# A change to a kernel

A Trainium2 kernel in raw Bass. Each change is traced through the code before it is run; then its result is given, and at the end why.

## The inputs

From the reference program:

~~~python
D_MODEL = 1024
BATCH = 1
SEQ = 1024
DEPTH = 1
CHUNK = 64
N_META = 16
BLOCK = 128
HEAD_DIM = 64
SWA_WINDOW = 128
SWA_WIN_CHUNKS = SWA_WINDOW // CHUNK
SWA_Q_HEADS = 8
SWA_KV_HEADS = 2
SWA_GROUP = SWA_Q_HEADS // SWA_KV_HEADS
SWA_WIDTH = SWA_Q_HEADS * HEAD_DIM
SWA_KV_WIDTH = SWA_KV_HEADS * HEAD_DIM
FOX_HEADS = 8
FOX_WIDTH = FOX_HEADS * HEAD_DIM
RMS_EPS = 1e-6
ATTN_SCALE = HEAD_DIM ** -0.5
NEG_INF = -1e30
IN_SPLITS = (SWA_WIDTH, SWA_KV_WIDTH, SWA_KV_WIDTH, SWA_WIDTH,
             FOX_WIDTH, FOX_WIDTH, FOX_WIDTH, FOX_WIDTH, FOX_HEADS,
             D_MODEL, D_MODEL)
D_IN = sum(IN_SPLITS)
kernel_name = "hybrid_swa_sink_fox_gated_block"
_drawn_inputs = setup_inputs
def setup_inputs(seed: int = 0) -> dict:
    key = jax.random.key(seed)
    ks = jax.random.split(key, 12)
    f32 = jnp.float32
    x = jax.random.normal(ks[0], (BATCH, SEQ, D_MODEL), f32)
    meta_tokens = jax.random.normal(ks[1], (N_META, D_MODEL), f32)
    g_pre = 1.0 + 0.1 * jax.random.normal(ks[2], (DEPTH, D_MODEL), f32)
    w_in = jax.random.normal(ks[3], (DEPTH, D_MODEL, D_IN), f32) * D_MODEL ** -0.5
    b_forget = 3.0 + 0.5 * jax.random.normal(ks[4], (DEPTH, FOX_HEADS), f32)
    b_gate = 0.1 * jax.random.normal(ks[5], (DEPTH, 2, D_MODEL), f32)
    sinks = 0.5 * jax.random.normal(ks[6], (DEPTH, SWA_KV_HEADS, SWA_GROUP), f32)
    w_up_swa = jax.random.normal(ks[7], (DEPTH, SWA_WIDTH, D_MODEL), f32) * SWA_WIDTH ** -0.5
    w_up_fox = jax.random.normal(ks[8], (DEPTH, FOX_WIDTH, D_MODEL), f32) * FOX_WIDTH ** -0.5
    w_out = jax.random.normal(ks[9], (DEPTH, D_MODEL, D_MODEL), f32) * D_MODEL ** -0.5
    g_post = 1.0 + 0.1 * jax.random.normal(ks[10], (DEPTH, D_MODEL), f32)
    return {"x": x, "meta_tokens": meta_tokens, "g_pre": g_pre, "w_in": w_in,
            "b_forget": b_forget, "b_gate": b_gate, "sinks": sinks,
            "w_up_swa": w_up_swa, "w_up_fox": w_up_fox, "w_out": w_out, "g_post": g_post}
def setup_inputs(seed=0):
    import zlib
    import numpy as np
    out = dict(_drawn_inputs(seed))
    spreads = {}
    factors = {}
    for name, (base, spread) in spreads.items():
        noise = np.random.default_rng([zlib.crc32(name.encode()), seed]).standard_normal(out[name].shape)
        drawn = base * np.exp(spread * noise) if base else spread * noise
        out[name] = __import__('jax').numpy.asarray(drawn.astype(out[name].dtype))
    for name, factor in factors.items():
        out[name] = (out[name] * factor).astype(out[name].dtype)
    return out
~~~

## The kernel

This version passes the check below. Parts that the changes do not touch are left out, as marked.

~~~python
from contextlib import ExitStack
import numpy as np
import concourse.bass as bass
from concourse import mybir
F32 = mybir.dt.float32
F32R = mybir.dt.float32r
BF16 = mybir.dt.bfloat16
ALU = mybir.AluOpType
ACT = mybir.ActivationFunctionType
P = 128
D_MODEL = 1024
SEQ = 1024
N_META = 16
LENGTH = SEQ + N_META
HEAD = 64
HEADS = 8
CHUNK = 64
KT = D_MODEL // P
HK = KT // 2
NQ = SEQ // P
NK = NQ + 1
BANK = 512
EPS = 1e-6
SCALE = HEAD ** -0.5
MASK = -1e30
BIG = 3e38
PAIRS = 4
W_SWA = N_META + CHUNK + P
# ... lines 29 to 34 left out
TOKENS = [(0, N_META + 2 * P)] + [(N_META + 2 * P * x, 2 * P) for x in range(1, 4)]
PLAIN = [("f", 0), ("ks", 0), ("kf", 0), ("vs", 0), ("vf", 0), ("kf", 1), ("vf", 1), ("kf", 2), ("vf", 2), ("vf", 3),
         ("kf", 3)]
COUPLES = ([(("qf", x), ("qf", x + 1)) for x in (0, 2)] + [(("qs", x), ("qs", x + 1)) for x in (0, 2)]
           + [(("zs", x), ("zs", x + 1)) for x in (0, 2)] + [(("zf", x), ("zf", x + 1)) for x in (0, 2)]
           + [((b, x), (b, x + 1)) for b in ("ga", "gf") for x in (0, 2, 4, 6)])
N_COUPLES = len(COUPLES)
# ... lines 42 to 49 left out
MAX_BANK, MAX_RING = 6, 2
MAX_START, MAX_PER_HEAD = 13, 11
S_BANKS, MS_BANKS, Y_BANKS, Y_SWA_BANK = (6, 7, 4), (0, 5), (1, 2), 3
# ... lines 53 to 58 stand in the diff
AGAIN_RING = 3
def steepness(hh):
    return 2.0 ** -hh
def plain_steps():
    number = {name: e for e, name in enumerate(PLAIN)}
    steps, count = [], {"chunk": 0, "group": 0, "act": 0, "dve": 0, "stage": 0, "high": 0, "plain": 0}
    def chunk(e, c):
        kind, j = PLAIN[e]
        st = dict(kind="project", name=PLAIN[e], entry=e, c=c, t0=TOKENS[c][0], w=TOKENS[c][1], k=count["chunk"])
# ... lines 68 to 70 left out
        st = dict(kind="drain", ch=ch)
# ... lines 72 to 88 left out
        return dict(kind="values", entry=e, name=PLAIN[e], groups=groups)
# ... lines 90 to 93 left out
    steps.append(dict(kind="u_square", n=0))
# ... lines 95 to 119 left out
    turn = 0
# ... lines 121 to 166 left out
        for y, (t, x, c0, w, last) in enumerate(todo):
# ... lines 168 to 171 left out
def pieces_of(t):
    n = t + 1
    k = -(-(N_META + P * n) // BANK)
    per = sorted(n // k + (1 if x < n % k else 0) for x in range(k))
    out, at = [], 0
    for x, c in enumerate(per):
        w = P * c + (N_META if x == 0 else 0)
        out.append((at, w))
        at += w
    return out
def key_tile(q, i):
    r0 = max(BANK * q, P * i - N_META if i else 0)
    w = BANK * (q + 1) - r0
    keys = min(P, LENGTH - P * i)
    shift = r0 - (P * i - N_META)
    masked = min(P - shift, w) if shift < P else 0
    return r0, w, keys, masked, shift
def attention_steps():
    steps = []
    def score(i):
        return item("score", i)
    def trans(i):
        return item("trans", i)
    def item(kind, i):
        return dict(kind=kind, i=i, j=i // NQ, t=i % NQ)
# ... lines 197 to 214 stand in the diff
        if u:
            pj, pq, pi = units[u - 1]
            steps.append(dict(kind="values", j=pj, q=pq, i=pi, u=u - 1, first=pi == 0, last=pi == 4 * pq + 4))
        if slot:
            steps.append(item("exp", next_item))
            unnormed = next_item
# ... lines 221 to 253 stand in the diff
            st["who"] = "dve" if st["kind"] == "score" or st["kind"] == "trans" and st["i"] % 2 else "act"
            st["ms"] = len(uses)
            count[st["who"]] += 1
            uses.append((st["who"], count[st["who"]]))
        if st["kind"] == "split_y":
            st["n"] = splits
            splits += 1
    return steps, uses, units
# ... lines 262 to 265 left out
    steps, pairs = [], {}
    for n, (d, b, c) in enumerate(order):
        steps.append(dict(kind="up", d=d, b=b, c=c, n=n))
# ... lines 269 to 277 left out
        steps.append(dict(kind="out", n=n))
    return steps, {x: n for n, x in enumerate(order)}, pairs
def build(nc, x, meta_tokens, g_pre, w_in, b_forget, b_gate, sinks, w_up_swa, w_up_fox, w_out, g_post,
# ... lines 281 to 283 left out
    at = {x: i for i, x in enumerate(prods)}
    maxima, n_maxima = maxima_steps()
    steps_c, ms_uses, units = attention_steps()
# ... lines 287 to 297 left out
    zd = nc.dram_tensor("z_dram", (2 * PAIRS, P, SEQ), F32).ap()
    gd = nc.dram_tensor("g_dram", (2, KT, P, SEQ), F32).ap()
    max_dram = nc.dram_tensor("max_dram", (HEADS, NQ, P), F32).ap()
    windows = nc.dram_tensor("k_windows", (2, P, NQ, W_SWA), F32).ap()
    with ExitStack() as ctx:
        def sb(name, shape, dt=F32, on=ctx):
            return on.enter_context(nc.sbuf_tensor(name, shape, dt))
# ... lines 305 to 309 left out
        const = sb("const", [P, 2 * P + W_SWA], BF16)
        first_alibi = sb("first_alibi", [P, W_SWA], BF16)
        half_bg = sb("half_bg", [P, 2, KT])
        stat = sb("stat", [P, 10, NQ + 1])
        sink = sb("sink", [P, HEADS])
        neg_sink = sb("neg_sink", [P, HEADS])
# ... lines 316 to 324 stand in the diff
        max_rows = sb("max_rows", [2 * NQ, 2, P])
        ph1 = ExitStack()
        uA_hi = sb("uA_hi", [P, KT, HALF], F32R, on=ph1)
# ... lines 328 to 336 left out
        f_x = sb("f_x", [HEADS, LENGTH], on=early)
        f_e = sb("f_e", [HEADS, LENGTH], on=early)
        f_ones = sb("f_ones", [HEADS, LENGTH], on=early)
        neg_c_rows = sb("neg_c_rows", [HEADS, LENGTH], on=early)
# ... lines 341 to 371 left out
        ph2 = ExitStack()
        QA, QB, KA, KB, VF = [None] * 2, [None] * 2, [None] * 2, [None] * 2, [None] * 2
        def query_tiles(n):
            QA[n] = sb(f"QA{n}", [P, 2, SEQ], F32R, on=ph2)
            QB[n] = sb(f"QB{n}", [P, 2, SEQ], F32R, on=ph2)
        def key_tiles(n):
            KA[n] = sb(f"KA{n}", [P, 2, LENGTH], F32R, on=ph2)
            KB[n] = sb(f"KB{n}", [P, 2, LENGTH], F32R, on=ph2)
        key_tiles(0)
        VF[1] = sb("VF1", [P, NK, P], on=ph2)
        p_fox = sb("p_fox", [P, PT_RING, BANK], on=ph2)
        sb("gap", [P, 64], on=ph2)
        y = sb("y", [P, 2 * PAIRS, SEQ], on=ph2)
        query_tiles(0)
        v_a = sb("v_a", [P, NQ, P], on=ph2)
        v_b = sb("v_b", [P, NQ, P], on=ph2)
        VF[0] = sb("VF0", [P, NK, P], on=ph2)
        sb("gap1", [P, 896], on=ph2)
# ... lines 390 to 400 stand in the diff
        ph2.close()
        ph3 = ExitStack()
        m_lo = sb("m_lo", [P, KT, SEQ], F32R, on=ph3)
# ... lines 404 to 406 left out
        y_hi = sb("y_hi", [P, 2 * PAIRS, SEQ], F32R, on=before_out)
# ... lines 408 to 438 left out
        alibi = const[:, 2 * P:]
# ... lines 440 to 479 left out
        product_done = sem("product_done")
# ... lines 481 to 488 left out
        max_stored = sem("max_stored")
# ... lines 490 to 496 left out
        halves_ready = sems("halves_ready", 2)
        z_loaded = sems("z_loaded", 2 * PAIRS)
        ms_filled = sem("ms_filled")
# ... lines 500 to 503 left out
        swa_rec = sem("swa_rec")
        swa_normed = sem("swa_normed")
        swa_valued = sem("swa_valued")
        swa_y = sem("swa_y")
        tile_done = sem("tile_done")
# ... lines 509 to 512 left out
        fox_y = sem("fox_y")
        y_hi_ready = sem("y_hi_ready")
        y_split = sem("y_split")
# ... lines 516 to 553 left out
        for e, (kind, j) in enumerate(PLAIN):
# ... lines 555 to 562 left out
        for st in steps_a:
# ... lines 564 to 570 left out
        for st in steps_a:
# ... lines 572 to 586 left out
        def u_group(low, n, half):
            if n <= 4:
                c0, r = (0, N_META) if n == 0 else (N_META + (n - 1) * P, P)
                return (uA_lo if low else uA_hi)[:, HK * half:HK * half + HK, c0:c0 + r]
            c0 = (n - 5) * P
# ... lines 592 to 608 left out
        def op_source(p, name):
            if name[0] == "S":
                return s_sum[:, int(name[1]) - 1]
            slot = raw[:, 2 * (p % 2) + (0 if name[1] == "1" else 1)]
# ... lines 613 to 666 left out
        for st in steps_c:
            if st["kind"] == "fin":
                fin_n[st["j"], st["q"]] = len(fin_n) + 1
        Y_SPLITS = sum(1 for st in steps_c if st["kind"] == "split_y")
        FOX_LOADS = 12
        MAX_LOADS = 4
        ITEMS = PAIRS * NQ
# ... lines 674 to 679 left out
        for st in steps_a:
# ... lines 681 to 690 left out
        trans_ms = {st["i"]: st["ms"] for st in steps_c if st["kind"] == "trans"}
        den_ms = {2 * st["j"] + st["q"]: st["ms"] for st in steps_c if st["kind"] == "den"}
        acc_free, acc_total = {}, 0
        for st in steps_c:
# ... lines 695 to 713 left out
        def prep_waits(engine, i):
# ... lines 715 to 717 left out
            elif i >= OPS:
                engine.wait_ge(product_done, i - OPS + 1)
            if name[0] == "S":
                engine.wait_ge(sums_ready, 4 * p + {"S1": 1, "S2": 2, "S3": 3, "S4": 4}[name])
            else:
                engine.wait_ge(*couple_target[p, 0 if name[1] == "1" else 1])
        def store_halves(queue, n, who, before):
            for x in range(2):
                cols = slice(x * BANK, (x + 1) * BANK)
                queue.wait_ge(result_ready[who], before + x + 1)
                queue.dma_start(out_v[n][:, cols], result[:, n % 2, cols]).then_inc(out_stored[n % 2], 16)
        def natural(n):
            return PS[:, 2 * (n % 4):2 * (n % 4) + 2, :].rearrange("p a b -> p (a b)")
        def load_queries_fox(queue, j):
            n, done = j % 2, fox_loaded[j]
            q_hi, q_lo = (qd[PAIRS + j, x] for x in range(2))
            for half in (Q0, Q1):
                queue.dma_start(QA[n][half].bitcast(F32),
                                q_hi.rearrange("(g r) t -> r g t", g=2)).then_inc(done, 16)
            for h, half in enumerate((Q0, Q1)):
                queue.dma_start(QB[n][half, h, :].bitcast(F32), q_lo[half]).then_inc(done, 16)
            for h, row in enumerate((HEAD, 0)):
                queue.dma_start(QB[n][row:row + 1, h, :].bitcast(F32),
                                max_dram[2 * j + h].rearrange("(o t) q -> o (t q)", o=1)).then_inc(done, 16)
        def load_keys_fox(queue, j):
            n, done = j % 2, fox_loaded[j]
            k_hi, k_lo = (kd[1 + j, x] for x in range(2))
            for half, src in ((Q0, k_hi), (Q1, k_lo)):
                queue.dma_start(KA[n][half].bitcast(F32),
                                src.rearrange("(g r) t -> r g t", g=2)).then_inc(done, 16)
            for h, half in enumerate((Q0, Q1)):
                queue.dma_start(KB[n][half, h, :].bitcast(F32), k_hi[half]).then_inc(done, 16)
        def load_values(queue, j):
            n, done = j % 2, fox_loaded[j]
            queue.dma_start(VF[n][:, 0:NQ, :], vd[1 + j, 0:SEQ].rearrange("(i p) d -> p i d", p=P)).then_inc(done, 16)
            queue.dma_start(VF[n][0:N_META, NQ, :], vd[1 + j, SEQ:LENGTH]).then_inc(done, 16)
        @block.sync
        def _(sp):
# ... lines 756 to 763 left out
            def load_couple(p):
                if p < 2:
                    sp.wait_ge(w_ready, 9 + 2 * p)
                else:
                    sp.wait_ge(op_ready, at[p - 2, "A22"] + 1)
# ... lines 769 to 773 left out
            def load_x(n):
                if n == 0:
                    sp.dma_start(x_all[0:N_META, 0, :], meta_tokens).then_inc(x_loaded[0], 16)
                else:
                    sp.dma_start(x_all[:, n, :], x_v[n - 1]).then_inc(x_loaded[n], 16)
            def load_queries(j, half):
                cols = slice(half * BANK, (half + 1) * BANK)
                q_hi, q_lo = (qd[j, x].rearrange("(g r) t -> r g t", g=2)[:, :, cols] for x in range(2))
                sp.dma_start(QAs[Q0, :, cols].bitcast(F32), q_hi).then_inc(q_swa_loaded[half], 16)
                sp.dma_start(QAs[Q1, :, cols].bitcast(F32), q_hi).then_inc(q_swa_loaded[half], 16)
                sp.dma_start(QBs[Q0, :, cols].bitcast(F32), q_lo).then_inc(q_swa_loaded[half], 16)
            def load_maxima(head):
                if head:
                    sp.wait_ge(max_scored, n_maxima // HEADS * head)
                    sp.wait_ge(max_reduced, n_maxima // HEADS * head)
# ... lines 789 to 800 left out
            def load_up(d):
                if d >= UP_SLOTS:
                    sp.wait_ge(up_done, max(up_number[d - UP_SLOTS, b, c] for b in range(2) for c in range(2)) + 1)
                cols = slice(d * P, (d + 1) * P)
                slot = up_raw[d % UP_SLOTS]
                for g in range(2):
                    sp.dma_start(slot[g * HEAD:(g + 1) * HEAD, 0:PAIRS, :],
                                 wus_v[g][:, :, cols]).then_inc(up_loaded[d % UP_SLOTS], 16)
                sp.dma_start(slot[:, PAIRS:KT, :], wuf_v[:, :, cols]).then_inc(up_loaded[d % UP_SLOTS], 16)
            def load_tanh(m):
                if m >= 4:
                    sp.wait_ge(m_ready, m - 3)
                d, c = m // 2, m % 2
                sp.dma_start(tanh_g[:, m % 4, :, :], gd[:, d, :, c * BANK:(c + 1) * BANK].rearrange("b p t -> p b t")
                             ).then_inc(tanh_loaded[m % 4], 16)
            with nc.allow_non_contiguous_dma(reason="small constants"):
# ... lines 817 to 832 left out
                for st in steps_a:
# ... lines 834 to 849 left out
                    elif st["kind"] == "values":
                        kind, j = st["name"]
                        v = vd[0 if kind == "vs" else 1 + j]
                        for g in st["groups"]:
# ... lines 854 to 856 left out
                            if len(tiles) == 1:
                                sp.dma_start(v[SEQ:LENGTH], src[0:N_META, 0:P]).then_inc(staged_a[n % SLOTS_A], 16)
# ... lines 859 to 868 left out
                for i, (p, name) in enumerate(prods):
# ... lines 870 to 873 left out
                    if i == 12:
                        stage_a_stored(sp, count_a["stage"])
                        for x in range(2):
# ... lines 877 to 880 left out
                            for dst, what in ((windows[x][:, :, A_ROWS:], real),
# ... lines 882 to 884 left out
                                sp.dma_start(dst, what).then_inc(windows_stored, 16)
                    if i in results:
                        r = results[i]
                        cols = slice(r["half"] * BANK, (r["half"] + 1) * BANK)
# ... lines 889 to 891 left out
                        if kind[0] == "q":
                            q = qd[j + (0 if kind == "qs" else PAIRS)]
                            sp.dma_start(q[0][:, cols], stage_b[:, s, :].bitcast(F32)).then_inc(staged_b[s], 16)
                            s = (r["use"] + 1) % SLOTS_B
                            dst = q[1][:, cols]
                        elif kind[0] == "z":
                            dst = zd[j + (0 if kind == "zs" else PAIRS)][:, cols]
                        else:
                            dst = gd[0 if kind == "ga" else 1, j][:, cols]
                        sp.dma_start(dst, stage_b[:, s, :].bitcast(F32)).then_inc(staged_b[s], 16)
                    if i - 1 in turns:
                        j = turns[i - 1]
# ... lines 904 to 957 stand in the diff
                sp.wait_ge(ms_filled, den_ms[2 * PAIRS - 2] + 1)
# ... lines 959 to 968 stand in the diff
                for d in range(2, KT):
                    load_tanh(2 * d)
                    load_tanh(2 * d + 1)
                    if d + 1 < KT:
                        load_up(d + 1)
# ... lines 974 to 983 left out
        def _(pool):
# ... lines 985 to 989 left out
            def split_up(d):
# ... lines 991 to 994 left out
            for st in steps_a:
                kind = st["kind"]
                if kind == "split_w":
# ... lines 998 to 1000 left out
                    if PLAIN[e][0] == "f":
                        cols = slice(0, HEADS)
                        nc.gpsimd.tensor_tensor(w_forget[:, :, F_LOW:F_LOW + HEADS], raw[:, s, :, cols],
                                                w_forget[:, :, cols].bitcast(F32),
# ... lines 1005 to 1019 left out
            for i in range(len(prods)):
                if i + OPS < len(prods):
                    prep_low(i + OPS)
# ... lines 1023 to 1029 stand in the diff
                                            ALU.mult).then_inc(swa_normed, 1)
                elif kind == "values":
                    j, q, i, u = st["j"], st["q"], st["i"], st["u"]
                    f = 2 * j + q
                    r0, w, keys, masked, shift = key_tile(q, i)
                    c0 = r0 - BANK * q
                    if i == 0 and f >= 2:
                        pool.wait_ge(ms_filled, den_ms[f - 2] + 1)
                    if q == 1 and i == 0:
                        continue
                    for h in range(2):
                        n = 2 * u + h
                        dst = acc[0:keys, f % 2, h, c0:c0 + w]
# ... lines 1043 to 1053 left out
            for st in steps_d:
# ... lines 1055 to 1063 left out
                elif kind == "out" and st["n"] < NQ - 1:
                    n = st["n"]
                    pool.wait_ge(again_loaded[n], 16)
                    for x in range(1 if n < NQ - 2 else 2):
                        cols = slice(0, D_MODEL) if n < NQ - 2 else slice(x * BANK, (x + 1) * BANK)
# ... lines 1069 to 1073 left out
        def _(act):
# ... lines 1075 to 1078 left out
            def split_up(d):
# ... lines 1080 to 1090 left out
            for st in steps_a:
# ... lines 1092 to 1123 left out
                elif kind == "forget" and st["t"] == 0:
# ... lines 1125 to 1127 left out
                    nc.scalar.activation(f_e[:, :], f_e[:, :], ACT.Ln, bias=1.0).then_inc(f_back, 1)
# ... lines 1129 to 1152 left out
            for i, (p, name) in enumerate(prods):
                if name == "A11":
# ... lines 1155 to 1157 left out
                    if p >= 2:
                        act.wait_ge(folded, fold_n[p - 2, "A12"])
                    act.wait_ge(product_done, i + 1)
                    nc.scalar.activation(e1[:, p % 2, :], product(p, name), ACT.Copy).then_inc(e1_ready, 1)
                if i in results:
# ... lines 1163 to 1171 left out
                    else:
                        b = 0 if kind == "ga" else 1
                        nc.scalar.activation(dst.bitcast(F32), src, ACT.Tanh, scale=0.5,
                                             bias=half_bg[:, b, r["j"]:r["j"] + 1]).then_inc(consumed, 1)
                if i in turns:
                    j = turns[i]
                    act.wait_ge(max_turned, j + 1)
                    if j >= 2:
                        act.wait_ge(max_stored, 16 * (j - 1))
# ... lines 1181 to 1184 left out
            for st in steps_c:
                kind = st["kind"]
                if kind == "tile":
                    j, q, i, u = st["j"], st["q"], st["i"], st["u"]
                    r0, w, keys, masked, shift = key_tile(q, i)
                    for h in range(2):
                        n = 2 * u + h
                        act.wait_ge(tile_done, n + 1)
                        if n >= PT_RING:
                            act.wait_ge(fox_valued, (n - PT_RING) // 2 + 1)
                            act.wait_ge(acc_done, acc_free[n - PT_RING])
                        nc.scalar.activation(p_fox[0:keys, n % PT_RING, 0:w],
                                             PS[0:keys, S_BANKS[n % S_RING], 0:w], ACT.Exp,
# ... lines 1198 to 1209 stand in the diff
                elif kind == "trans" and st["who"] == "act":
                    i = st["i"]
                    act.wait_ge(ms_filled, st["ms"] + 1)
# ... lines 1213 to 1216 left out
                elif kind == "den":
# ... lines 1218 to 1220 left out
                    act.wait_ge(ms_filled, st["ms"] + 1)
                    nc.scalar.activation(den_row[:, :], PS[:, MS_BANKS[st["ms"] % 2], :],
                                         ACT.Copy).then_inc(ms_freed["act"], 1)
                elif kind == "split_y":
                    s, cols = st["s"], slice(BANK * st["c0"], BANK * st["c1"])
                    act.wait_ge(fox_valued, PER * (PAIRS - 1))
# ... lines 1227 to 1232 stand in the diff
                    split_up(st["d"])
            for st in steps_d:
                kind = st["kind"]
                if kind == "split_up":
# ... lines 1237 to 1239 left out
                    split_up(st["d"])
# ... lines 1241 to 1271 left out
        def _(dve):
            chain = [0]
            def link(ins):
                chain[0] += 1
                ins.then_inc(dve_chain, 1)
                dve.wait_ge(dve_chain, chain[0])
# ... lines 1278 to 1282 left out
            def weight_sums(p, part):
                if part == 0:
                    for x in range(2):
                        dve.wait_ge(*couple_target[p, x])
                    if p:
                        dve.wait_ge(op_ready, at[p - 1, "S4"] + 1)
# ... lines 1289 to 1307 left out
            for st in steps_a:
# ... lines 1309 to 1374 left out
                elif kind == "forget" and st["t"] == 0:
# ... lines 1376 to 1379 left out
                    nc.vector.tensor_copy(first_alibi[:, 0:N_META], alibi[:, 0:N_META]).then_inc(cleared, 1)
                    nc.vector.memset(first_alibi[:, N_META:A_ROWS], MASK).then_inc(cleared, 1)
                    nc.vector.tensor_copy(first_alibi[:, A_ROWS:], alibi[:, A_ROWS:]).then_inc(cleared, 1)
# ... lines 1383 to 1392 left out
                elif kind == "t_val":
# ... lines 1394 to 1411 left out
                    ins = nc.vector.tensor_tensor(v, a, b, op)
# ... lines 1413 to 1451 left out
            for i, (p, name) in enumerate(prods):
                if p == N_COUPLES - 1 and name in ("A12", "S3"):
                    dve.wait_ge(product_done, i)
                    for h, part in ((0, Q1), (1, Q0)):
                        if name == "A12":
                            nc.vector.memset(QB[0][part, h, :].bitcast(F32), 0.0).then_inc(halves_ready[0], 1)
# ... lines 1458 to 1462 left out
                elif (p, name) == (N_COUPLES - 1, "S4"):
                    dve.wait_ge(product_done, i)
                    for h, part in ((0, Q1), (1, Q0)):
                        nc.vector.memset(QB[1][part, h, :].bitcast(F32), 0.0).then_inc(halves_ready[1], 1)
                if name == "S2":
                    if p == 0:
                        stage_a_stored(dve, count_a["stage"])
                    if p:
                        dve.wait_ge(folded, fold_n[p - 1, "S4"])
                    dve.wait_ge(e1_ready, p + 1)
                    dve.wait_ge(product_done, i + 1)
                    nc.vector.tensor_tensor(u2[:, :], e1[:, p % 2, :], product(p, name), ALU.add).then_inc(folded, 1)
                elif name == "S3":
                    dve.wait_ge(folded, fold_n[p, "U2"])
                    dve.wait_ge(product_done, i + 1)
                    nc.vector.tensor_tensor(u3[:, :], u2[:, :], product(p, name), ALU.add).then_inc(folded, 1)
                r = results.get(i)
                if r:
                    if r["before"]:
                        dve.wait_ge(*freed_by(r["before"]))
                    dve.wait_ge(product_done, i + 1)
                    if name != "A12":
                        dve.wait_ge(folded, fold_n[p, "U4" if name == "S4" else "U3"])
# ... lines 1486 to 1510 left out
                elif kind[0] == "z":
                    dst = stage_b[:, n % SLOTS_B, :].bitcast(F32)
                    dve.wait_ge(consumed, r["consumed"])
                    nc.vector.scalar_tensor_tensor(out=dst, in0=dst, scalar=1.0, in1=src, op0=ALU.add,
# ... lines 1515 to 1539 stand in the diff
                                                       PS[:, MS_BANKS[st["ms"] % 2], g * W_SWA:(g + 1) * W_SWA],
                                                       bias, -steepness(hh), neg_sink[:, hh:hh + 1], ALU.add, ALU.min,
# ... lines 1542 to 1551 stand in the diff
                    dve.wait_ge(ms_filled, st["ms"] + 1)
                    if i >= PSWA_RING:
                        dve.wait_ge(swa_valued, i - PSWA_RING + 1)
                    nc.vector.tensor_copy(p_t[:, i % PSWA_RING, :], PS[:, MS_BANKS[st["ms"] % 2], :]
                                          ).then_inc(ms_freed["dve"], 1)
                elif kind == "pv_swa":
                    i, j, t = st["i"], st["j"], st["t"]
                    tok = slice(t * P, (t + 1) * P)
                    dve.wait_ge(z_loaded[j], 16)
                    dve.wait_ge(swa_valued, i + 1)
                    nc.vector.scalar_tensor_tensor(out=y[:, j, tok], in0=PS[:, Y_SWA_BANK, 0:P],
                                                   scalar=0.5, in1=y[:, j, tok], op0=ALU.mult,
                                                   op1=ALU.mult).then_inc(swa_y, 1)
                elif kind == "rec":
                    f, c = 2 * st["j"] + st["q"], st["c"]
                    cols = slice(P * c, P * (c + 1))
                    dve.wait_ge(ms_freed["act"], ms_uses[den_ms[f]][1])
                    nc.vector.reciprocal(den_row[:, cols], den_row[:, cols]).then_inc(rec_done, 1)
                elif kind == "fin":
# ... lines 1571 to 1574 left out
                    dve.wait_ge(z_loaded[PAIRS + j], 16)
# ... lines 1576 to 1579 left out
                elif kind == "split_y":
                    s, cols = st["s"], slice(BANK * st["c0"], BANK * st["c1"])
                    dve.wait_ge(y_hi_ready, st["n"] + 1)
                    nc.vector.tensor_tensor(y_lo[:, s, cols], y[:, s, cols], y_hi[:, s, cols].bitcast(F32),
                                            ALU.subtract).then_inc(y_split, 1)
            for st in steps_d:
# ... lines 1586 to 1607 left out
                elif kind == "out":
# ... lines 1609 to 1622 left out
                    for x in range(1 if n < NQ - 2 else 2):
                        cols = slice(0, D_MODEL) if n < NQ - 2 else slice(x * BANK, (x + 1) * BANK)
# ... lines 1625 to 1627 left out
                    if n == NQ - 1:
                        dve.wait_ge(again_loaded[n], 16)
                        for x in range(2):
                            cols = slice(x * BANK, (x + 1) * BANK)
# ... lines 1632 to 1636 left out
        def _(pe):
# ... lines 1638 to 1701 left out
            for i, (p, name) in enumerate(prods):
# ... lines 1703 to 1717 left out
                ins.then_inc(product_done, 1)
# ... lines 1719 to 1723 left out
                for st in maxima.get(i, []):
                    head, t, n, w, c0 = st["head"], st["t"], st["n"], st["w"], st["c0"]
# ... lines 1726 to 1737 left out
            for st in steps_c:
                kind = st["kind"]
                if kind == "score":
# ... lines 1741 to 1753 left out
                    ins.then_inc(ms_filled, 1)
                elif kind == "tile":
# ... lines 1756 to 1759 left out
                    if u == 0:
                        pe.wait_ge(max_reduced, n_maxima)
                        pe.wait_ge(max_copied, PAIRS)
                        pe.wait_ge(folded, fold_n[N_COUPLES - 1, "U2"])
# ... lines 1764 to 1766 left out
                    for h in range(2):
# ... lines 1768 to 1773 left out
                        if not masked:
                            ins.then_inc(tile_done, 1)
                    if masked:
                        for h in range(2):
                            pe.matmul(PS[0:keys, S_BANKS[(2 * u + h) % S_RING], 0:masked], causal[:, 0:keys],
                                      ident_b[:, shift:shift + masked], start=False, stop=True).then_inc(tile_done, 1)
                elif kind == "values":
# ... lines 1781 to 1783 left out
                    c0 = r0 - BANK * q
# ... lines 1785 to 1788 left out
                    for h in range(2):
                        x = 2 * u + h
                        pe.wait_ge(fox_exp, x + 1)
                        ins = pe.matmul(PS[h * HEAD:(h + 1) * HEAD, Y_BANKS[f % 2], c0:c0 + w],
# ... lines 1793 to 1795 left out
                elif kind == "den":
# ... lines 1797 to 1802 left out
                    ins.then_inc(ms_filled, 1)
                elif kind == "trans":
                    i, k = st["i"], st["ms"]
                    pe.wait_ge(swa_normed, i + 1)
                    ms_wait(pe, k)
# ... lines 1808 to 1814 stand in the diff
                    i, t = st["i"], st["t"]
                    who, v = ms_uses[trans_ms[i]]
                    pe.wait_ge(ms_freed[who], v)
                    if i == 0:
                        pe.wait_ge(folded, n_fold)
                    else:
                        pe.wait_ge(swa_y, i)
# ... lines 1822 to 1828 left out
            for st in steps_d:
                kind = st["kind"]
                if kind == "up":
                    d, b, c = st["d"], st["b"], st["c"]
                    s = d % UP_SLOTS
# ... lines 1834 to 1840 stand in the diff
                        pe.wait_ge(fox_exp, 2 * len(units))
                        pe.wait_ge(fox_y, 2 * PAIRS if b else 2 * PAIRS - 1)
                        pe.wait_ge(swa_y, ITEMS)
# ... lines 1844 to 1850 left out
                elif kind == "out":
# ... lines 1852 to 1860 left out
                    for k, half in order:
# ... lines 1862 to 1864 left out
                        cols = slice(half * BANK, (half + 1) * BANK)
# ... lines 1866 to 1875 left out
def constants():
# ... lines 1877 to 1887 left out
    alibi = np.where(ok[:, None, :], -slopes[None, :, None] * dist[:, None, :], MASK)
# ... lines 1889 to 1906 left out
~~~

## The check

Each version is built for the chip and then run in the instruction-level simulator with its race detector on. The run must end, and the outputs must be finite and agree with the reference within bounds. A version can fail by a data race, a semaphore race, a deadlock, NaN or inf, wrong values, a read of memory that it has not written, or a refusal by the build. The simulator fills memory that was never written with NaN and refuses most reads of bytes that still belong to an earlier tile. The race detector takes semaphore waits and drains, with what follows from them, as order. Queue order serves between TensorE's matmuls and transposes, except in the row-tile case below; on another engine it does not order a compute instruction's write after an earlier compute instruction's read, whatever the distance. It also counts as data races, when nothing orders them, two engines on one PSUM bank and 32-partition quadrant, reads included; two matmuls from different row tiles of one tiling mode into one bank and quadrant; and two Pool instructions in which different Q7 cores both read or both write the same 16 partitions, the cores being counted from each operand's start partition. A wait on an engine's compute instruction covers its earlier compute instructions. Most reads of SBUF or PSUM bytes last written under another tensor's name are refused, padding included.

## Change 1, to the kernel above

~~~diff
--- before.py
+++ after.py
@@ -53,6 +53,7 @@
 S_RING = len(S_BANKS)
 PT_RING = 6
 PSWA_RING = 2
+PROB_RING = 3
 UP_BANK = {(0, 0, 0): 0, (0, 0, 1): 1, (0, 1, 0): 2, (0, 1, 1): 3, (1, 0, 0): 7, (1, 0, 1): 5, (1, 1, 0): 4,
            (1, 1, 1): 6}
 UP_SLOTS = 3
@@ -197,18 +198,23 @@
     ITEMS = PAIRS * NQ
     units = [(j, q, i) for j in range(PAIRS) for q in range(2) for i in range(4 * q + 5)]
     per = len(units) // PAIRS
-    spread = per * (PAIRS - 1) - 1
-    next_item, unnormed, untransposed, unvalued = 0, None, None, None
+    spread = len(units) - 8
+    next_item, unnormed, normed, untransposed, unvalued = 0, None, None, None, None
     closing = []
     for u, (j, q, i) in enumerate(units):
         first, last = i == 0, i == 4 * q + 4
         x = u % per
-        if x == 0 and j + 1 < PAIRS:
-            steps.append(dict(kind="load_fox", j=j + 1))
         steps.append(dict(kind="tile", j=j, q=q, i=i, u=u, first=first, last=last))
+        if j + 1 < PAIRS:
+            for turn, what in ((1, "load_queries"), (2, "load_z"), (3, "load_keys"), (5, "load_values")):
+                if x == turn:
+                    steps.append(dict(kind=what, j=j + 1, u=u))
+        if (j, x) in ((0, 7), (0, 9)):
+            steps.append(dict(kind="load_up", d=(x - 7) // 2, u=u))
+        untransposed, normed = normed, unnormed
         if unnormed is not None:
             steps.append(item("norm", unnormed))
-            untransposed, unnormed = unnormed, None
+            unnormed = None
         slot = next_item < ITEMS and (u + 1) * ITEMS // spread > u * ITEMS // spread
         if slot:
             steps.append(score(next_item))
@@ -221,33 +227,32 @@
             next_item += 1
         if closing and closing[0][0] <= u:
             steps += closing.pop(0)[1]
-        if untransposed is not None:
-            if unvalued is not None:
-                steps.append(item("pv_swa", unvalued))
-            steps.append(trans(untransposed))
-            unvalued, untransposed = untransposed, None
-        elif unvalued is not None and not slot:
+        if unvalued is not None:
             steps.append(item("pv_swa", unvalued))
             unvalued = None
+        if untransposed is not None:
+            steps.append(trans(untransposed))
+            unvalued = untransposed
         if last:
             closing.append((u + 2, [dict(kind="den", j=j, q=q)]))
             closing.append((u + 3, [dict(kind="rec", j=j, q=q, c=c) for c in range(2)]))
             closing.append((u + 4, [dict(kind="rec", j=j, q=q, c=c) for c in (2, 3)] + [dict(kind="fin", j=j, q=q)]))
-        if j == PAIRS - 1 and x in (1, 3, 5, 7, 9, 11):
-            steps.append(dict(kind="split_y", s=x // 2, c0=0, c1=2))
-        if j == PAIRS - 1 and x >= 12:
-            steps.append(dict(kind="split_y", s=x // 2, c0=0, c1=2) if x == 12 else
-                         dict(kind="split_y", s=7, c0=0, c1=1))
-        if j == PAIRS - 1 and x == 4:
-            steps.append(dict(kind="split_up", d=0))
-        if j == PAIRS - 1 and x == 8:
-            steps.append(dict(kind="split_up", d=1))
+        if j == PAIRS - 1:
+            turn = {1: 0, 3: 1, 5: 2, 7: PAIRS + 2, 9: PAIRS - 1, 10: PAIRS, 11: PAIRS + 1}
+            if x in turn:
+                steps.append(dict(kind="split_y", s=turn[x], c0=0, c1=2))
+            if x == 12:
+                steps.append(dict(kind="split_y", s=2 * PAIRS - 1, c0=0, c1=1))
+            if x == 4:
+                steps.append(dict(kind="split_up", d=0))
+            if x == 8:
+                steps.append(dict(kind="split_up", d=1))
     j, q, i = units[-1]
     steps.append(dict(kind="values", j=j, q=q, i=i, u=len(units) - 1, first=False, last=True))
     for _, extra in closing:
         steps += extra
-    steps.append(dict(kind="split_y", s=7, c0=1, c1=2))
-    assert next_item == ITEMS and unvalued is None and unnormed is None
+    steps.append(dict(kind="split_y", s=2 * PAIRS - 1, c0=1, c1=2))
+    assert next_item == ITEMS and unvalued is None and unnormed is None and untransposed is None and normed is None
     uses, count, splits = [], {"dve": 0, "act": 0}, 0
     for st in steps:
         if st["kind"] in ("score", "trans", "den"):
@@ -316,9 +321,9 @@
         bf = sb("bf", [HEADS, 1])
         neg_c_col = sb("neg_c_col", [P, NK, HEADS])
         q_scale = sb("q_scale", [P, PAIRS + 1])
-        neg_max = sb("neg_max", [P, 2, 2])
-        den = sb("den", [P, 2, 2])
-        rec = sb("rec", [P, 2, 2])
+        neg_max = sb("neg_max", [P, PROB_RING, 2])
+        den = sb("den", [P, PROB_RING, 2])
+        rec = sb("rec", [P, PROB_RING, 2])
         piece_max = sb("piece_max", [P, 3])
         neg_max_fox = sb("neg_max_fox", [P, 2, 2, NQ])
         neg_max_r = sb("neg_max_r", [P, 2, 2 * NQ], F32R)
@@ -390,11 +395,11 @@
         query_tiles(1)
         key_tiles(1)
         acc = sb("acc", [P, 2, 2, BANK], on=ph2)
-        probs = sb("probs", [P, 2, 2, W_SWA + 1], on=ph2)
+        probs = sb("probs", [P, PROB_RING, 2, W_SWA + 1], on=ph2)
         p_t = sb("p_t", [P, PSWA_RING, BANK], on=ph2)
         den_row = sb("den_row", [P, BANK], on=ph2)
         far_alibi = sb("far_alibi", [P, 2, W_SWA], on=ph2)
-        sb("gap2", [P, 6360], on=ph2)
+        sb("gap2", [P, 5942], on=ph2)
         QAs = sb("QAs", [P, 2, SEQ], F32R, on=ph2)
         QBs = sb("QBs", [P, 2, SEQ], F32R, on=ph2)
         kk_s = sb("kk_s", [P, 2, NQ, W_SWA], F32R, on=ph2)
@@ -904,54 +909,65 @@
                         sp.wait_ge(max_copied, j + 1)
                         sp.dma_start(max_dram[2 * j:2 * j + 2].rearrange("h t q -> (h t) q"),
                                      max_rows[:, j % 2, :]).then_inc(max_stored, 16)
-                    if i == at[N_COUPLES - 1, "A11"]:
+                    if i == MAX_START + MAX_PER_HEAD * (HEADS - 1) + 7:
                         sp.wait_ge(max_reduced, n_maxima)
                         sp.wait_ge(max_scored, n_maxima)
                         sp.wait_ge(windows_stored, 16 * 8)
                         for x, rows_ in enumerate((Q0, Q1)):
                             sp.dma_start(kk_s[rows_].bitcast(F32), windows[x].rearrange(
                                 "(g r) t w -> r g t w", g=2)).then_inc(swa_loaded, 16)
-                    elif (p, name) == (N_COUPLES - 1, "S2"):
+                    elif (p, name) == (N_COUPLES - 2, "S4"):
                         stage_b_stored(sp, Q_USES)
                         sp.wait_ge(op_ready, len(prods))
-                        for half in range(2):
-                            load_queries(0, half)
+                        load_queries(0, 0)
+                    elif (p, name) == (N_COUPLES - 1, "S2"):
+                        sp.wait_ge(product_done, i + 1)
+                        load_values(sp, 0)
                     elif (p, name) == (N_COUPLES - 1, "S1"):
-                        sp.wait_ge(product_done, at[p, "S2"] + 1)
+                        sp.wait_ge(product_done, i + 1)
+                        sp.wait_ge(halves_ready[0], 2)
+                        sp.wait_ge(max_stored, 16 * PAIRS)
+                        load_queries_fox(sp, 0)
+                    elif (p, name) == (N_COUPLES - 1, "A12"):
+                        load_keys_fox(sp, 0)
                         sp.dma_start(v_a[0:A_ROWS, 0, :], vd[0, 0:A_ROWS]).then_inc(swa_loaded, 16)
                         sp.dma_start(v_a[0:N_META, 1:, :], vd[0, 0:N_META].rearrange("p (o d) -> p o d", o=1)
                                      .to_broadcast([N_META, NQ - 1, P])).then_inc(swa_loaded, 16)
                         tokens = vd[0, N_META:].rearrange("(t p) d -> p t d", p=P)
                         sp.dma_start(v_a[N_META:A_ROWS, 1:, :], tokens[CHUNK:, 0:NQ - 1, :]).then_inc(swa_loaded, 16)
                         sp.dma_start(v_b[:, :, :], tokens).then_inc(swa_loaded, 16)
-                        sp.wait_ge(halves_ready[0], 2)
-                        sp.wait_ge(max_stored, 16 * PAIRS)
-                        load_queries_fox(sp, 0)
-                    elif (p, name) == (N_COUPLES - 1, "A12"):
-                        sp.wait_ge(product_done, i + 1)
-                        load_keys_fox(sp, 0)
-                        load_values(sp, 0)
+                def load_z(j):
+                    for slot in (j, PAIRS + j):
+                        sp.dma_start(y[:, slot, :], zd[slot]).then_inc(z_loaded[slot], 16)
                 stage_b_stored(sp, N_USES)
                 sp.wait_ge(product_done, len(prods))
                 sp.wait_ge(consumed, consumed_n)
-                for s in range(2 * PAIRS):
-                    slot = (s % 2) * PAIRS + s // 2
-                    sp.dma_start(y[:, slot, :], zd[slot]).then_inc(z_loaded[slot], 16)
+                load_z(0)
+                load_queries(0, 1)
                 sp.wait_ge(folded, n_fold)
                 for st in steps_c:
-                    if st["kind"] == "load_fox":
+                    kind = st["kind"]
+                    if kind == "load_queries":
                         j = st["j"]
+                        sp.wait_ge(tile_done, 2 * st["u"])
                         if j >= 2:
                             sp.wait_ge(fox_valued, PER * (j - 1))
                         else:
                             sp.wait_ge(halves_ready[1], 2)
                         load_queries_fox(sp, j)
-                        load_keys_fox(sp, j)
-                        load_values(sp, j)
-                        if j == 1:
-                            for d in range(2):
-                                load_up(d)
-                    elif st["kind"] == "score" and st["t"] % 4 == 3 and st["j"] + 1 < PAIRS:
+                    elif kind == "load_z":
+                        sp.wait_ge(tile_done, 2 * st["u"])
+                        load_z(st["j"])
+                    elif kind == "load_keys":
+                        sp.wait_ge(tile_done, 2 * st["u"])
+                        load_keys_fox(sp, st["j"])
+                    elif kind == "load_values":
+                        sp.wait_ge(tile_done, 2 * st["u"])
+                        load_values(sp, st["j"])
+                    elif kind == "load_up":
+                        sp.wait_ge(tile_done, 2 * st["u"])
+                        load_up(st["d"])
+                    elif kind == "score" and st["t"] % 4 == 3 and st["j"] + 1 < PAIRS:
                         sp.wait_ge(ms_filled, st["ms"] + 1)
                         load_queries(st["j"] + 1, st["t"] // 4)
                 sp.wait_ge(tile_done, 2 * len(units))
@@ -959,10 +975,9 @@
                 load_tanh(0)
                 sp.wait_ge(swa_valued, ITEMS)
                 sp.wait_ge(ms_filled, den_ms[2 * PAIRS - 1] + 1)
-                load_tanh(1)
-                load_tanh(2)
+                for m in range(1, 4):
+                    load_tanh(m)
                 sp.wait_ge(fox_y, 2 * PAIRS)
-                load_tanh(3)
                 load_up(2)
                 for k in range(HK):
                     sp.dma_start(wo_raw[:, k, :], wo_v[:, k, :]).then_inc(wo_loaded[k], 16)
@@ -1023,7 +1038,7 @@
             for st in steps_c:
                 kind = st["kind"]
                 if kind == "norm":
-                    i, b = st["i"], st["i"] % 2
+                    i, b = st["i"], st["i"] % PROB_RING
                     pool.wait_ge(swa_rec, i + 1)
                     scale = rec[:, b, :].rearrange("p (h o) -> p h o", o=1).to_broadcast([P, 2, W_SWA])
                     nc.gpsimd.tensor_tensor(probs[:, b, :, 0:W_SWA], probs[:, b, :, 0:W_SWA], scale,
@@ -1198,12 +1213,12 @@
                                              bias=neg_c_col[0:keys, i, 2 * j + h:2 * j + h + 1],
                                              scale=1.0).then_inc(fox_exp, 1)
                 elif kind == "exp":
-                    i, b = st["i"], st["i"] % 2
+                    i, b = st["i"], st["i"] % PROB_RING
                     act.wait_ge(swa_max, i + 1)
                     act.wait_ge(ms_freed["dve"], ms_uses[score_ms[i]][1])
                     act.wait_ge(swa_sink, i + 1)
-                    if i >= 2:
-                        act.wait_ge(swa_rec, i - 1)
+                    if i >= PROB_RING:
+                        act.wait_ge(swa_rec, i - PROB_RING + 1)
                     for g in range(2):
                         nc.scalar.activation(probs[:, b, g, :], probs[:, b, g, :], ACT.Exp, bias=neg_max[:, b, g:g + 1],
                                              scale=-1.0, accum_out=den[:, b, g:g + 1]).then_inc(swa_exp, 1)
@@ -1227,6 +1242,8 @@
                     if s < PAIRS:
                         act.wait_ge(swa_y, NQ * (s + 1))
                     else:
+                        if s < PAIRS + 2:
+                            act.wait_ge(swa_y, ITEMS)
                         act.wait_ge(fox_y, fin_n[s - PAIRS, st["c1"] - 1])
                     nc.scalar.activation(y_hi[:, s, cols], y[:, s, cols], ACT.Copy).then_inc(y_hi_ready, 1)
                 elif kind == "split_up":
@@ -1515,25 +1532,26 @@
                                                    op1=ALU.mult).then_inc(finished, 1)
             for st in steps_c:
                 kind = st["kind"]
-                if kind == "load_fox" and st["j"] == 1:
+                if kind == "load_z" and st["j"] == 1:
                     dve.wait_ge(product_done, len(prods))
                     for h, part in ((0, Q1), (1, Q0)):
                         nc.vector.memset(KB[1][part, h, :].bitcast(F32), 1.0).then_inc(halves_cleared, 1)
                 elif kind == "score":
-                    i, b = st["i"], st["i"] % 2
+                    i, b, a = st["i"], st["i"] % PROB_RING, st["i"] % 2
                     dve.wait_ge(ms_filled, st["ms"] + 1)
                     if i == 0:
                         for x in range(2):
                             link(nc.vector.tensor_copy(far_alibi[:, x, :], alibi))
                     if i >= 2:
-                        dve.wait_ge(ms_filled, trans_ms[i - 2] + 1)
                         dve.wait_ge(ms_freed["dve"], ms_uses[score_ms[i - 2]][1])
+                    if i >= PROB_RING:
+                        dve.wait_ge(ms_filled, trans_ms[i - PROB_RING] + 1)
                     if st["t"]:
-                        link(nc.vector.tensor_scalar(far_alibi[:, b, 0:N_META], alibi[:, 0:N_META],
+                        link(nc.vector.tensor_scalar(far_alibi[:, a, 0:N_META], alibi[:, 0:N_META],
                                                      -0.5 * P * st["t"], None, ALU.add))
                     nc.vector.tensor_copy(probs[:, b, :, W_SWA:], neg_sink[:, :].rearrange(
                         "p (g c) -> p g c", g=2)[:, :, st["j"]:st["j"] + 1]).then_inc(swa_sink, 1)
-                    bias = far_alibi[:, b, :] if st["t"] else first_alibi[:, :]
+                    bias = far_alibi[:, a, :] if st["t"] else first_alibi[:, :]
                     for g in range(2):
                         hh = st["j"] + PAIRS * g
                         nc.vector.tensor_tensor_reduce(probs[:, b, g, 0:W_SWA],
@@ -1542,10 +1560,10 @@
                                                        neg_max[:, b, g:g + 1]
                                                        ).then_inc(ms_freed["dve"] if g else swa_max, 1)
                 elif kind == "norm":
-                    i, b = st["i"], st["i"] % 2
+                    i, b = st["i"], st["i"] % PROB_RING
                     dve.wait_ge(swa_exp, 2 * (i + 1))
-                    if i >= 2:
-                        dve.wait_ge(swa_normed, i - 1)
+                    if i >= PROB_RING:
+                        dve.wait_ge(swa_normed, i - PROB_RING + 1)
                     nc.vector.reciprocal(rec[:, b, :], den[:, b, :]).then_inc(swa_rec, 1)
                 elif kind == "trans" and st["who"] == "dve":
                     i = st["i"]
@@ -1808,7 +1826,7 @@
                     for x, cols in enumerate((slice(0, A_ROWS), slice(A_ROWS, W_SWA))):
                         for g in range(2):
                             ins = pe.transpose(PS[0:cols.stop - cols.start, MS_BANKS[k % 2],
-                                                  (2 * x + g) * P:(2 * x + g + 1) * P], probs[:, i % 2, g, cols],
+                                                  (2 * x + g) * P:(2 * x + g + 1) * P], probs[:, i % PROB_RING, g, cols],
                                                ident[:, :])
                     ins.then_inc(ms_filled, 1)
                 elif kind == "pv_swa":
@@ -1834,7 +1852,7 @@
                     tok = slice(c * BANK, (c + 1) * BANK)
                     pe.wait_ge(up_ready, d + 1)
                     if d < 2:
-                        pe.wait_ge(y_split, (4, Y_SPLITS - 1 + c)[b])
+                        pe.wait_ge(y_split, (Y_SPLITS - 1, Y_SPLITS - 1 + c)[b])
                         for n in (len(ms_uses) - 2, len(ms_uses) - 1):
                             who, v = ms_uses[n]
                             pe.wait_ge(ms_freed[who], v)
~~~

### Trace

**Step 1. Hunks in order.**
- `PROB_RING = 3` is new.
- `attention_steps`: `spread` goes to `len(units) - 8`. The transpose moves one unit later, loads become separate steps, and the `split_y` order changes.
- `neg_max`, `den`, `rec` and `probs` gain a third slot. `gap2` drops from 6360 to 5942.
- SP: `kk_s`, `QAs`, `VF[0]`, `v_a/v_b`, z and fox loads move. The tanh waits change.
- Pool, ACT, DVE and PE: `i % 2` becomes `i % PROB_RING`. `far_alibi` keeps two slots through `a`.
- ACT `split_y` gains `swa_y, ITEMS`.
- PE: the `y_split` target for b=0 goes from 4 to `Y_SPLITS - 1`.

**Step 2. The schedule by hand.** There are 4 × 14 = 56 units, so `spread` = 48. Slots fall where (u+1)·32//48 rises: u = 1, 2, 4, 5, 7, 8, … Item 2k is scored at 3k+1 and item 2k+1 at 3k+2.
- u=1: score 0, exp 0.
- u=2: norm 0, score 1, exp 1.
- u=3: norm 1, trans 0.
- u=4: score 2, exp 2, pv 0, trans 1.
- u=5: norm 2, score 3, exp 3, pv 1.
- Middle, item 16: score 25, norm 26, trans 27, pv 28.
- Last, item 31: score 47, norm 48, trans 49, pv 50.

`unvalued` is emptied before it is set again, so no item is lost. The final assertion holds.

**Step 3. Is each slot of `probs` free when reused?** Score 3 at u=5 writes slot 0, whose last reader is trans 0 at u=3. DVE waits `ms_filled, trans_ms[i - PROB_RING] + 1`. For score 2k at 3k+1, trans 2k−3 stands at 3k−2. For score 2k+1 at 3k+2, trans 2k−2 stands at 3k. Both precede the score on PE, so there is order and no cycle. That transpose waited `swa_normed`, which follows `swa_rec` and `swa_exp`, so ACT's read of `neg_max` and of the sink column is covered too.

**Step 4. `den`, `rec`, `far_alibi` and `p_t`.** ACT's exp i waits `swa_rec, i - 2`, so reciprocal i−3 has read `den`. DVE's norm i waits `swa_normed, i - 2`, so Pool has read `rec` of i−3. `far_alibi[:, a]` is reused after two items, and DVE waits on the `ms_freed["dve"]` value of score i−2, whose last increment follows its read. `p_t` keeps two slots and waits `swa_valued, i - PSWA_RING + 1`. Trans i comes at s+2 and pv i−2 at s, so nothing stalls.

**Step 5. Can the MS banks or bank 3 deadlock?** The first uses are score 0, score 1, trans 0, score 2, trans 1, score 3, trans 2, score 4. Use k needs use k−2 freed. Score 2 (use 3) needs score 1, and trans 1 (use 4) needs trans 0, freed by ACT at u=3. Each freeing step stands earlier in the same list. `pv_swa` waits `swa_y, i`, which DVE gives in the previous pv step. `ms_uses` is numbered from the new list, so the counts follow.

**Step 6. Fox loads.** Queries issue 6 DMAs, keys 4, values 2: 12 = `FOX_LOADS`. For j=2 the queries step is at u=15. SP waits `tile_done` 30 and `fox_valued` 14, both met by tile 14 and the values of unit 13, which PE issues during u=14. Keys and values come later on SP, after that wait, so `KA[0]`, `KB[0]` and `VF[0]` are no longer read. For j=1, `halves_ready[1]` comes from the product loop. The `KB[1]` memset moves to u=2, covers the other halves from the DMA, and precedes tile 14.

**Step 7. z loads.** `load_z(0)` fills slots 0 and 4 before `steps_c`; `load_z(1)` runs at u=2. DVE pv 8 is at u=16 and waits `z_loaded[1]`. All eight slots are still loaded once.

**Step 8. End of the product loop.** `load_keys_fox` loses its explicit `product_done, i + 1` at A12. The store of A12's result stands before it in the same SP iteration, and that result follows DVE's wait on the same product; the store's wait itself is left out. `VF[0]` now goes after S2. In bytes after `KA[0]`: `v_a` 4096 + `v_b` 4096 + `VF0` 4608 + `gap1` 3584 = 16384, the size of one 8 × 512 float32 operand. This fits the old code's rule that `v_a` was safe after S2. `QAs` takes its `op_ready, len(prods)` wait along. Whether SP, held there at (14, S4), starves the staging slots rests on `SLOTS_B` and `OPS`, which are left out.

**Step 9. Space.** A slot of `probs` is 2 × 209 × 4 = 1672 bytes, and 418 × 4 = 1672 leaves `gap2`, so `QAs` keeps its offset in ph2. The small statistics grow by 8 bytes each.

**Step 10. Does tanh slot 3 now overwrite `den_row`?** `load_tanh(3)` no longer waits `fox_y`. From the start of ph2, `acc` begins at 132352, `probs` at 140544, `p_t` at 145568 and `den_row` at 149664; formerly `den_row` stood at 148000. If `tanh_g` overlays from `acc`, as the waits suggest, slot 3 ends at 148736. It then meets only `probs` and `p_t`, which `swa_valued, ITEMS` retires. The old overlap with `den_row` is gone. The declaration of `tanh_g` is left out.

**Step 11. `split_y`.** The order is 0, 1, 2, 6, 3, 4, 5, 7a, 7b: nine splits. At u=47, s=2 needs `swa_y` 24, and pv 23 is at u=38. At u=49, s=6 needs the fin of j=2, at u=45. At u=51, s=3 needs `swa_y` 32, and pv 31 is at u=50. At u=54, s=7 needs the fin of (3, 0), at u=50. Slots 4 and 5 of `y_hi` plausibly lie over `v_a/v_b`; the added `swa_y, ITEMS` covers that. PE's b=0 target of 8 includes s=3, which the old target of 4 would have missed; b=1 takes 8 and 9.

**Step 12. `y_lo` and `up_raw`.** Splits 0 and 1 (u=43, 45) now run while SWA scores still read `kk_s` and `QAs`. If `y_lo` lay over those, DVE's write would race. The declarations are left out; slots 0 to 5 could lie in `gap2`, and slot 6 is written after DVE has waited for score 31. No printed line shows an overlap.

**Step 13. Forecast.** No printed line gives a fault. The riskiest new access is reuse of the third `probs` slot, closed by `dve.wait_ge(ms_filled, trans_ms[i - PROB_RING] + 1)`. The remaining risk is a data race through an unseen overlay, `y_lo` first. A pass is expected.

Verdict before the run: it passes the check (chance of passing: 69 in 100).

### Result

The version passed the check.

## Why change 1 passed

A near version failed with a data race:

~~~text
RaceCondition: Single-core race (core 0)
WRITE(y_hi) without proper synchronization with prior op READ(v_a) which is PE instruction #3421, but this WRITE is only synchronized with PE instructions through #3418.
Prior Instruction I-9639 :  PE Matmult wait:S[swa_y]>=29 out=[dt.float32@PS_set+1536:[[4096, 64], [1, 128]]] in=[dt.float32@p_t_set+512:[[1024, 80], [1, 128]], dt.float32@v_a_set+640:[[1024, 80], [1, 64]]] start_tensor_calc=True stop_tensor_calc=False tile_size=(128, 64) tile_position=(0, 0) 
[cut]
~~~

From that version to this one:

~~~diff
--- before.py
+++ after.py
@@ -199,5 +199,5 @@
     units = [(j, q, i) for j in range(PAIRS) for q in range(2) for i in range(4 * q + 5)]
     per = len(units) // PAIRS
-    spread = len(units) - 6
+    spread = len(units) - 8
     next_item, unnormed, normed, untransposed, unvalued = 0, None, None, None, None
     closing = []
@@ -239,5 +239,5 @@
             closing.append((u + 4, [dict(kind="rec", j=j, q=q, c=c) for c in (2, 3)] + [dict(kind="fin", j=j, q=q)]))
         if j == PAIRS - 1:
-            turn = {1: 0, 3: 1, 5: 2, 7: PAIRS, 9: PAIRS + 1, 11: PAIRS + 2}
+            turn = {1: 0, 3: 1, 5: 2, 7: PAIRS + 2, 9: PAIRS - 1, 10: PAIRS, 11: PAIRS + 1}
             if x in turn:
                 steps.append(dict(kind="split_y", s=turn[x], c0=0, c1=2))
@@ -250,5 +250,4 @@
     j, q, i = units[-1]
     steps.append(dict(kind="values", j=j, q=q, i=i, u=len(units) - 1, first=False, last=True))
-    steps.append(dict(kind="split_y", s=PAIRS - 1, c0=0, c1=2))
     for _, extra in closing:
         steps += extra
@@ -1244,4 +1243,6 @@
                         act.wait_ge(swa_y, NQ * (s + 1))
                     else:
+                        if s < PAIRS + 2:
+                            act.wait_ge(swa_y, ITEMS)
                         act.wait_ge(fox_y, fin_n[s - PAIRS, st["c1"] - 1])
                     nc.scalar.activation(y_hi[:, s, cols], y[:, s, cols], ACT.Copy).then_inc(y_hi_ready, 1)
~~~

The fragile place is `y_hi`, which reuses bytes of `v_a`. Its declaration is printed without an offset, but the message pairs WRITE(y_hi) with READ(v_a). PE waits `swa_y` >= 29 there, so it is `pv_swa` of item 29; offset 640 = 5 × 128 fits t = 5.

In the near version `spread` was 50. Item 29 was then scored at u=46 and its `pv_swa` came at u=49, the unit where `7: PAIRS` put the split of slot 4. ACT waited there for `fox_valued` and for `fox_y` of an early head pair, neither of which covers the late SWA matmuls. The split with s = 3, which waits `swa_y` 32, came only after the last unit. Slot 4 is the likely writer; the message does not name it.

Now `9: PAIRS - 1, 10: PAIRS, 11: PAIRS + 1` puts s = 3 at u=51, before 4 and 5, so ACT has met `swa_y` 32 first. `act.wait_ge(swa_y, ITEMS)` states the same bound. DVE raises `swa_y` after `swa_valued`, so all 32 reads of `v_a` and `v_b` are finished. Item 31's `pv_swa` is at u=50, so the wait ends. The old kernel also split s = 3 before s = 4.

The rule is from the message and the check: one engine's write needs order, from waits or drains and what follows from them, after another engine's prior read of the same bytes.

On a chip. No chip run of this version is shown, and a pass in the simulator leaves that open.

The trace in hindsight. The forecast was right. Step 11 decided it: it guessed the `v_a`/`v_b` overlay and closed it with `swa_y, ITEMS`. It did not say that the wait of s = 3 for 32, ahead in ACT's order, already covers slots 4 and 5.

Step 5 is false in "score 3, trans 2, score 4": the den of (0, 0) falls at u=6, between score 3 and trans 2. Step 12 is false in "slots 0 to 5 could lie in `gap2`": if `y_lo`, whose declaration is left out, has the shape and type of `y_hi`, six slots take 24576 bytes and `gap2` has 23768.

In step 8, "after `KA[0]`" misleads: the printed declarations put `v_a` directly after `query_tiles(0)`, with `KB[0]`, `VF[1]`, `p_fox`, `gap` and `y` also in between; the sum of 16384 holds.

Steps 8, 10 and 12 rested on left-out lines. The pass settles their doubts for the simulator: the staging slots, `tanh_g` over `den_row`, and `y_lo`. Step 13 ranked the third `probs` slot above the place where the near version broke.

To carry over. When a schedule is stretched or its steps reordered, check each write into an overlaid buffer for a wait that covers the last reader of the old bytes. An order that came from an earlier step on the same engine is lost when that step moves behind the write.
